# A change to a kernel

A Trainium2 kernel in raw Bass. Each change is traced through the code before it is run; then its result is given, and at the end why.

## The inputs

From the reference program:

~~~python
D_MODEL = 1024
BATCH = 1
SEQ = 256
DEPTH = 2
CHUNK = 64
Q_BLOCK = 128
PLE_DIM = 256
D_FF = 2816
CONV_DIM = 512
CONV_GROUPS = 8
CONV_K = 3
N_HEADS = 8
NOPE_DIM = 128
ROPE_DIM = 64
V_DIM = 128
Q_LORA = 384
KV_LORA = 256
ROPE_THETA = 10000.0
EPS = 1e-6
QK_DIM = NOPE_DIM + ROPE_DIM
ATTN_SCALE = QK_DIM ** -0.5
IN_SPLITS = (CONV_DIM, CONV_DIM, CONV_DIM, Q_LORA, KV_LORA, ROPE_DIM, D_MODEL, D_MODEL)
IN_COLS = sum(IN_SPLITS)
HEAD_DIM = 64
ATTN_WIDTH = D_MODEL // 2
ATTN_HEADS = ATTN_WIDTH // HEAD_DIM
KV_HEADS = 2
GROUP = ATTN_HEADS // KV_HEADS
IDX_HEADS = 16
IDX_DIM = 64
INDEX_TOPK = 256
CONV_WIDTH = D_MODEL // 4
CONV_KERNEL = 31
POOL_WIDTH = D_MODEL // 4
POOL_GROUPS = 4
POOL_GROUP_DIM = POOL_WIDTH // POOL_GROUPS
POOL_WINDOWS = (2, 4, 8, 16)
POOL_PAD = max(POOL_WINDOWS)
MIX_WIDTH = ATTN_WIDTH + CONV_WIDTH + POOL_WIDTH
D_FF_2 = 4 * D_MODEL
ROPE_THETA_2 = 500000.0
ROPE_DIM_2 = HEAD_DIM // 4
MAX_POS_OFFSET = 1024
NORM_EPS = 1e-6
LN_EPS = 1e-5
def setup_inputs(seed=0):
    out = dict(first_inputs(seed))
    for name, value in second_inputs(seed + 1).items():
        if name != "x":
            out[name + "_2"] = value
    return out
def setup_inputs(seed=0):
    import zlib
    import numpy as np
    out = dict(_drawn_inputs(seed))
    spreads = {}
    factors = {'q_norm': 3.255, 'kv_norm': 2.881, 'conv_ln_b_2': 4.396}
    for name, (base, spread) in spreads.items():
        noise = np.random.default_rng([zlib.crc32(name.encode()), seed]).standard_normal(out[name].shape)
        drawn = base * np.exp(spread * noise) if base else spread * noise
        out[name] = __import__('jax').numpy.asarray(drawn.astype(out[name].dtype))
    for name, factor in factors.items():
        out[name] = (out[name] * factor).astype(out[name].dtype)
    return out
~~~

## The kernel

This version passes the check below. Parts that the changes do not touch are left out, as marked.

~~~python
import math
from contextlib import ExitStack
import numpy as np
import concourse.bass as bass
from concourse import mybir
F32 = mybir.dt.float32
F32R = mybir.dt.float32r
I32 = mybir.dt.int32
ALU = mybir.AluOpType
ACT = mybir.ActivationFunctionType
AX_X = mybir.AxisListType.X
P = 128
T = 256
TB = T // P
D = 1024
KD = D // P
NB = KD // 2
DEPTH = 2
F_FF = 2816
FF_STEPS = F_FF // 256
F_MLP = 4096
MLP_STEPS = F_MLP // 256
# ... lines 23 to 35 left out
CONV = 512
HEADS = 8
PAIRS = HEADS // 2
QK_DIM = 192
SCALE1 = QK_DIM ** -0.5
IN_B, IN_C, IN_V, IN_Q, IN_GC, IN_GM = 0, 512, 1024, 1536, 2240, 3264
# ... lines 42 to 67 left out
def ffn_chunks(up, down, steps, before_last=()):
# ... lines 69 to 71 left out
    for j in range(1, steps):
        out += ups(j) + [(down, (j - 1) * 256, 2, 0, D)]
    return out + list(before_last) + [(down, (steps - 1) * 256, 2, 0, D)]
def mlp_chunks(up, down, steps):
# ... lines 76 to 78 left out
    for j in range(3, steps):
        out += one(j) + [(down, (j - 3) * 256, 2, 0, D)]
    return out + [(down, j * 256, 2, 0, D) for j in range(steps - 3, steps)]
def chunks_1():
    out = ffn_chunks("ffn1_w_gu", "ffn1_w_down", FF_STEPS)
    out += [("w_in", 0, KD, IN_Q + i * 256, 256) for i in range(3)]
    out += [("w_in", 0, KD, at, 256) for at in CVB]
    conv_gate = [("w_in", 0, KD, IN_GC + i * 256, 256) for i in range(4)]
# ... lines 87 to 95 stand in the diff
    out += [("w_ple_gate", 0, KD, i * 256, 256) for i in range(4)]
    return out
def chunks_2():
# ... lines 99 to 101 left out
    out += [("w_out_2", row, 2, 0, D) for row in (768, 0, 256)]
    out += [("conv_pw_2", 0, 2, 0, 256)]
    out += [("w_out_2", 512, 2, 0, D)]
    out += mlp_chunks("w_up_2", "w_down_2", MLP_STEPS)
    out += [("ple_proj_2", 0, 2, 0, D)]
# ... lines 107 to 119 left out
    for block, layer in ALL:
        if CHUNK_AT[block, layer] <= at < CHUNK_AT[block, layer] + len(CHUNKS[block]):
            return (block, layer), at - CHUNK_AT[block, layer]
# ... lines 123 to 129 stand in the diff
G1 = F2 + 34
QK2, A2, G2_IN, KV2, P2, Q2, PW2, M2 = 0, 2, 3, 7, 8, 9, 14, 16
QI2 = (None, 4, 5, 6)
# ... lines 133 to 139 left out
U1 = dict(f1=0, a=22, b=25, c=32, e=33, w=84, vec=88, p=89, f2=90, proj=112, gate=116)
UNITS1 = 120
def e_units():
# ... lines 143 to 152 stand in the diff
    out["gc", 0] = U1["c"]
    assert at == U1["w"]
    return out
UE = e_units()
# ... lines 157 to 171 left out
    def __init__(self, sem, one, two, tokens=0, before=0, between=0):
        self.sem, self.tokens = sem, tokens
# ... lines 174 to 179 left out
    def after(self, here, event):
        block, layer = here
        names = self.names.get(block)
        n = names.index(event) if names is not None and isinstance(event, (str, tuple)) else event
        value = self.tokens + self.base[block] + n + 1
        return layer * self.per[block] + value if block in (1, 2) else value
    def at(self, here, event):
        return self.sem, self.after(here, event)
    def event(self, here, name):
        names = self.names[here[0]]
        at = self.made[here[0]]
        assert at // len(names) == here[1] and names[at % len(names)] == name, (name, at)
        self.made[here[0]] += 1
        return self.sem
# ... lines 194 to 205 left out
def build(nc, ins, out):
    with ExitStack() as ctx:
# ... lines 208 to 232 left out
        fa = sb("fa", [P, 7704])
# ... lines 234 to 257 left out
        lat = cut(fa, 0, 6, T)
        lat_sq = cut(fa, 2048, 5, T)
        merged = cut(fa, 0, KD, T)
        smla = cut(fa, 2048, KD, T)
        bg = cut(fa, 4096, 4, T)
        cg = cut(fa, 5120, 4, T)
# ... lines 264 to 275 stand in the diff
        yh, yl = cut(ra, 8192, 4, T), cut(ra, 9216, 4, T)
        vh, vl = cut(ra, 4608, 2, TB, T), cut(ra, 5632, 2, TB, T)
        preh, prel = ra[:, 6656:6912], ra[:, 6912:7168]
# ... lines 279 to 303 left out
        py = cut(fa, 5788, 2, T)
# ... lines 305 to 321 left out
        x_sb = cut(fa, 0, TB, D)
        rot = fa[:, 6400:6656]
        turns = cut(fa, 6656, 2, T)
        out_sb = cut(fa, 0, TB, D)
# ... lines 326 to 339 left out
        unit_ready = Signal(semaphore("unit_ready"), UNITS1, UNITS2, before=4)
        unit_taken = Taken([semaphore(f"unit_taken{i}") for i in range(WORK)], UNITS1, UNITS2, before=4)
        acc_step = Signal(semaphore("acc_step"), 2 * (FF_STEPS - 1) + PAIRS - 1, 3 + MLP_STEPS - 1)
# ... lines 343 to 359 left out
                            ["pre", "var", "mixpost", "mlppre", "mlppost"], between=1)
        spread_ready = Signal(semaphore("spread_ready"), 0, ["mixpost", "mlppost"])
        silu_ready = Signal(semaphore("silu_ready"), 2 * FF_STEPS, 0)
# ... lines 363 to 371 stand in the diff
        part_1 += [("merged", b) for b in range(NB)] + ["p"]
        part_2 = ["poolw", "kit", ("qit", 0), ("qit", 1), ("qit", 2), ("qit", 3), "v", "kd", "kt", ("qt", 0), ("qt", 1), "pooly"]
        part_2 += [("pt", 0), "pool"] + [("pt", hd) for hd in range(1, 6)] + ["ota", ("pt", 6), ("pt", 7), "otb", "ly", "pw", "p"]
        part_hi = Signal(semaphore("part_hi"), part_1, part_2)
        part_lo = Signal(semaphore("part_lo"),
                         ["krpre", "lat", "kr", "y"] + [("rope", hp) for hp in range(PAIRS)]
                         + [("merged", b) for b in range(NB)],
                         ["poolw", "pooly", "ly"])
        vec_out = Signal(semaphore("vec_out"),
# ... lines 381 to 426 left out
        def release(here, c):
            block = here[0]
            if block == 1:
                for f, u, first in ((F1, U1["f1"], 0), (F2, U1["f2"], FF_STEPS - 1 + PAIRS - 1)):
                    if f <= c < f + 32 or (f, c) == (F1, F1 + 32) or (f, c) == (F2, F2 + 33):
# ... lines 432 to 435 left out
                        if c >= f + 32:
                            return acc_done, NB - 1 + (0 if f == F1 else 2 * NB)
                        j, kind = divmod(c - f + 1, 3)
                        if kind == 2:
                            return acc_step, first + j - 1
# ... lines 441 to 443 left out
                if c < B1:
                    return unit_ready, U1["a"] + c - A1
                if c < B1 + 2:
                    return unit_ready, U1["b"] + c - B1
                if c < C1:
                    return unit_ready, U1["b"] + 1 + c - B1
                if c == C1:
                    return unit_ready, U1["c"]
                if c < W1:
# ... lines 453 to 461 stand in the diff
                    return unit_ready, U1["w"] + c - W1
                return unit_ready, U1["gate"] + c - G1
# ... lines 464 to 470 left out
            if c < M2:
                return acc_step, c - WO2_POOL
            if c < G2:
                for j in range(MLP_STEPS):
                    if c == up_chunk(j):
                        return unit_ready, U2["up", j]
                    if c == down_chunk(j):
                        return (acc_step, 3 + j) if j < MLP_STEPS - 1 else (acc_done, 2 * NB - 1)
# ... lines 479 to 497 left out
        def _(sp):
# ... lines 499 to 544 left out
            for layer in range(DEPTH):
                here = (2, layer)
                sp.wait_ge(part_lo.sem, part_lo.after(here, -part_lo.per[2]))
# ... lines 548 to 569 left out
        def _(gp):
# ... lines 571 to 579 left out
            for layer in range(DEPTH):
# ... lines 581 to 592 left out
                gp.wait_ge(vec_out.sem, vec_out.after(here, "glu"))
# ... lines 594 to 619 left out
        def _(act):
            def split_hi(here, c):
# ... lines 622 to 628 left out
                if permuted(here, c):
# ... lines 630 to 632 left out
                    act.activation(dst[:, :, 256:384].rearrange("p k (h n) -> p k h n", h=2), src[:, :, :, 128:192],
                                   ACT.Copy).then_inc(hi_done.sem, 1)
                    return
                _, _, tiles, _, cols = chunk_shape(here, c)
                act.activation(w_hi[:, s, 0:tiles * cols], raw[:, r, 0:tiles * cols], ACT.Copy).then_inc(hi_done.sem, 1)
            def next_hi(here, c):
                if CHUNK_AT[here] + c + LEAD < N_ALL:
                    split_hi(here, c + LEAD)
# ... lines 641 to 659 left out
            def make_scale_std(here, first):
# ... lines 661 to 663 left out
                act.activation(std_col, sums[:, 1, 0:TB], ACT.Sqrt, scale=1.0 / D, bias=eps).then_inc(col_ready.sem, 1)
                act.activation(std[:, 0, :], sums[:, 0, :], ACT.Sqrt, scale=1.0 / D, bias=eps).then_inc(
# ... lines 666 to 674 left out
            def hi_of_unit(here, unit, name, dst, src):
                act.wait_ge(unit_ready.sem, unit_ready.after(here, unit))
                act.activation(dst, src, ACT.Copy).then_inc(part_hi.event(here, name), 1)
            def ffn(here, f, u, name, use, third=None, after_std=None):
# ... lines 679 to 687 left out
                def hid_hi(j):
                    act.wait_ge(hid_ready.sem, hid_ready.after(here, e + j))
                    if j >= 2:
                        act.wait_ge(acc_step.sem, acc_step.after(here, release(here, f + 3 * j - 2)[1]))
                    act.activation(hh[:, j % 2, :, :], hid[:, j % 2, :, :], ACT.Copy).then_inc(hh_ready.sem, 1)
# ... lines 693 to 695 left out
                for j in range(1, FF_STEPS):
# ... lines 697 to 711 left out
            act.activation(w_hi[:, 0, 0:CH // 2], raw[:, 0, 0:CH // 2], ACT.Copy).then_inc(first_hi, 1)
            for layer in range(DEPTH):
                here = (1, layer)
                if layer == 0:
                    act.wait_ge(vec_ready.sem, 2)
                    norm_hi(here, 0, V1_FFN1, lambda b: (h_new, b - NB), squares=False, banks=(0,))
                    act.activation(w_hi[:, 0, CH // 2:], raw[:, 0, CH // 2:], ACT.Copy).then_inc(hi_done.sem, 1)
# ... lines 719 to 724 left out
                    act.activation(rot_r[:, :, :], rot.rearrange("p (a b) -> p a b", a=2), ACT.Copy).then_inc(start_sin, 1)
                ffn(here, F1, U1["f1"], "ffn1", 0, None if layer else rope_tables)
                norm_hi(here, 1, V1_MIX, lambda b: (acc_taken, b), banks=(0,))
                next_hi(here, F1 + 32)
                norm_hi(here, 1, V1_MIX, lambda b: (acc_taken, b), banks=range(1, NB))
                next_hi(here, A1)
                make_std(here, "mix")
                for i in range(1, 3):
                    next_hi(here, A1 + i)
                act.wait_ge(*unit_taken.at(here, U1["a"] + 2))
                act.activation(lat_sq, lat[:, 0:5, :], ACT.Square).then_inc(sq_ready.sem, 1)
                act.activation(krph, lat[:, 5, :], ACT.Copy).then_inc(part_hi.event(here, "krpre"), 1)
                next_hi(here, B1)
                next_hi(here, B1 + 1)
# ... lines 739 to 742 left out
                act.wait_ge(vec_out.sem, vec_out.after(here, "latn"))
                for k in range(5):
                    last = act.activation(lath[:, k, :], lat[:, k, :], ACT.Copy, scale=column(here, V1_QN + k))
                last.then_inc(part_hi.event(here, "lat"), 1)
                act.wait_ge(vec_out.sem, vec_out.after(here, "krsum"))
                act.activation(ka[0:64, 0, 0, :], kr1[0:64, :], ACT.Copy)
# ... lines 749 to 762 stand in the diff
                        u = UE[f"pt{hd}", hp]
                        hi_of_unit(here, u, (f"pt{hd}", hp), pth[:, hd, :], bank(u)[:, 0:384])
                def output_hi(hp):
                    hi_of_unit(here, UE["o", hp], ("o", hp), oh, bank2(UE["o", hp]))
# ... lines 767 to 787 stand in the diff
                            last = act.activation(p_sb[:, hd, a:a + n], s_sb[:, hd, a:a + n], ACT.Exp,
# ... lines 789 to 798 stand in the diff
                next_hi(here, c)
                act.activation(smla, smla, ACT.Sigmoid).then_inc(act_out.event(here, "gmla"), 1)
                next_hi(here, c + 1)
                for b in range(NB):
                    if b == NB - 1:
                        conv_gate(3)
                    act.wait_ge(vec_out.sem, vec_out.after(here, ("merged", b)))
                    act.activation(mh[:, 2 * b:2 * b + 2, :], merged[:, 2 * b:2 * b + 2, :], ACT.Copy).then_inc(
                        part_hi.event(here, ("merged", b)), 1)
# ... lines 808 to 815 left out
                for i in range(4):
                    act.wait_ge(unit_ready.sem, unit_ready.after(here, U1["proj"] + i))
                    act.activation(pp[:, 2 * i:2 * i + 2, :], bank2(U1["proj"] + i), ACT.Copy).then_inc(
# ... lines 819 to 826 left out
                def next_layer(b):
                    if layer == 0:
                        norm_hi((1, 1), 0, V1_FFN1, lambda b: (h_new, b - NB), banks=(b,))
                    else:
                        act.wait_ge(h_new.sem, h_new.after(mid, b - NB))
                        for k in (2 * b, 2 * b + 1):
                            act.activation(xh[:, k, :], h[:, k, :], ACT.Copy, scale=joint[:, k:k + 1]).then_inc(xh_ready.sem, 1)
# ... lines 834 to 852 left out
            for layer in range(DEPTH):
# ... lines 854 to 857 left out
                act.activation(pwh[:, :, :], pw[:, :, :], ACT.Copy).then_inc(part_hi.event(here, "poolw"), 1)
                def rows_of(unit, rope, slot):
                    act.wait_ge(*vec_out.at(here, ("rope", rope)))
# ... lines 861 to 868 left out
                def some_taps(n):
                    for j in [taps_left.pop(0) for _ in range(n)]:
                        if j == 1:
                            act.wait_ge(*vec_out.at(here, "glu"))
# ... lines 873 to 885 left out
                def pe_taps():
                    act.wait_ge(*pe_taps_done.at(here, 0))
                    act.wait_ge(*tap_added.at(here, LAST_TAP - 3))
                    act.activation(taps[(LAST_TAP - 1) % 3], acc[:, 3, :].rearrange("p (a t) -> p a t", a=2),
                                   ACT.Copy).then_inc(taps_made.sem, 1)
                def index_queries(c):
                    hi_of_unit(here, U2["qit", c], ("qit", c), qih[:, c % 2, :, :], bank2(U2["qit", c]))
                act.wait_ge(*vec_out.at(here, ("rope", "qk")))
                for tb in range(TB):
# ... lines 895 to 897 left out
                    act.activation(tm[:, 0, tb, :], bank(unit)[:, 0:256], ACT.Copy, scale=rstd_col[:, tb:tb + 1]).then_inc(
# ... lines 899 to 908 left out
                act.activation(kb[64:128, 0, 2, :], bank(U2["kit"])[64:128, 0:T], ACT.Copy).then_inc(part_hi.event(here, "kit"), 1)
# ... lines 910 to 931 left out
                act.wait_ge(*vec_out.at(here, ("rope", "kv")))
# ... lines 933 to 935 left out
                last.then_inc(part_hi.event(here, "v"), 1)
# ... lines 937 to 941 left out
                last.then_inc(part_hi.event(here, "kd"), 1)
# ... lines 943 to 953 left out
                act.activation(kb[64:128, 0, 0:2, :], bank2(U2["kt"])[64:128, :, :], ACT.Copy).then_inc(part_hi.event(here, "kt"), 1)
# ... lines 955 to 958 left out
                act.activation(pyh, py, ACT.Copy).then_inc(part_hi.event(here, "pooly"), 1)
                some_taps(2)
                def exps(hd):
                    act.wait_ge(*vec_out.at(here, ("max", hd)))
# ... lines 963 to 967 left out
                def output(hd):
                    u = U2["out", hd]
                    act.wait_ge(*unit_ready.at(here, u))
                    act.wait_ge(*vec_out.at(here, ("rinv", hd)))
                    for tb in range(TB):
                        last = act.activation(ot[hd // 4][:, tb, hd % 4 * 64:hd % 4 * 64 + 64], bank(u)[:, tb * 64:tb * 64 + 64],
                                              ACT.Copy, scale=exp_rinv[:, 2 * hd + tb:2 * hd + tb + 1])
                    last.then_inc(unit_taken.of(u), 1)
                exps(0)
                some_taps(1)
                for hd in range(HEADS):
# ... lines 979 to 984 left out
                    if hd == 0:
# ... lines 986 to 990 left out
                        last.then_inc(part_hi.event(here, "pool"), 1)
# ... lines 992 to 1001 left out
                    if hd == 6:
                        act.wait_ge(*vec_out.at(here, "centred"))
# ... lines 1004 to 1012 left out
                act.wait_ge(*vec_out.at(here, "lnorm"))
# ... lines 1014 to 1018 left out
                act.activation(lyh, ln_s, ACT.Copy).then_inc(part_hi.event(here, "ly"), 1)
# ... lines 1020 to 1030 left out
                act.activation(token_std, bank(U2["mix"])[:, 0:TB], ACT.Sqrt, scale=1.0 / D, bias=eps_col).then_inc(
# ... lines 1032 to 1036 left out
                for j in range(MLP_STEPS):
                    if j + 1 < MLP_STEPS:
                        next_hi(here, up_chunk(j + 1))
                    if j >= 2:
                        next_hi(here, down_chunk(j - 2))
                        act.wait_ge(*acc_step.at(here, 3 + j - 2))
                    act.wait_ge(hid_ready.sem, hid_ready.after(here, j))
                    act.activation(hh[:, j % 2, :, :], hid[:, j % 2, :, :], ACT.Copy).then_inc(hh_ready.sem, 1)
# ... lines 1045 to 1052 left out
                act.activation(token_std, sums[:, 0, 0:TB], ACT.Sqrt, scale=1.0 / D, bias=eps_col).then_inc(
                    std_ready.event(here, "mlppost"), 1)
                for i in range(4):
                    act.wait_ge(unit_ready.sem, unit_ready.after(here, U2["proj", i]))
                    act.activation(pp2[:, 2 * i:2 * i + 2, :], bank2(U2["proj", i]), ACT.Copy).then_inc(
# ... lines 1058 to 1087 left out
            act.activation(out_sb[:, 1, 768:1024], bank(U2["gate", 0])[:, 0:T], ACT.Copy).then_inc(out_last, 1)
        @block_ctx.vector
        def _(v):
# ... lines 1091 to 1110 left out
            def next_lo(here, c):
                if CHUNK_AT[here] + c + LEAD < N_ALL:
                    split_lo(here, c + LEAD)
            def lo_part(here, name, dst, src, hi):
                v.wait_ge(part_hi.sem, part_hi.after(here, name))
                v.tensor_tensor(dst, src, hi.bitcast(F32), ALU.subtract).then_inc(part_lo.event(here, name), 1)
            def lo_of_unit(here, unit, name, dst, src, hi):
                v.wait_ge(part_hi.sem, part_hi.after(here, name))
# ... lines 1119 to 1121 left out
            def taken(here, unit):
                v.wait_ge(*unit_taken.at(here, unit))
# ... lines 1124 to 1190 left out
            def masked_scores(here, unit, slot, s, bias, scale, name, how=ALU.add):
# ... lines 1192 to 1198 left out
                last.then_inc(vec_out.event(here, ("max", name)), 1)
            def normalised(here, slot, p, name):
# ... lines 1201 to 1205 left out
                last.then_inc(vec_out.event(here, ("prob", name)), 1)
# ... lines 1207 to 1237 left out
            for layer in range(DEPTH):
# ... lines 1239 to 1253 left out
                ffn(here, F1, U1["f1"], "ffn1", 0, (1, V1_MIX), third=None if layer else rope_angles)
                next_lo(here, A1)
                make_rstd(here, "mix")
                for i in range(3):
                    scaled(here, U1["a"] + i, lat[:, 2 * i:2 * i + 2, :])
                    if i:
                        next_lo(here, A1 + i)
                lo_part(here, "krpre", krpl, lat[:, 5, :], krph)
                v.tensor_tensor(kr1, lat[:, 5, :], cos1, ALU.mult)
                chain(here, v.memset(z[:, :, 0:2], 0.0))
                scaled(here, U1["b"], cg[:, 0:2, :])
                next_lo(here, B1)
                scaled(here, U1["b"] + 1, cg[:, 2:4, :])
                next_lo(here, B1 + 1)
                ready(here, U1["b"] + 2)
                v.tensor_tensor(kr2, bank(U1["b"] + 2)[:, 0:T], sin1, ALU.mult).then_inc(
                    unit_taken.of(U1["b"] + 2), 1)
                taken(here, U1["b"] + 2)
                chain(here, v.tensor_tensor(kr1, kr1, kr2, ALU.add))
# ... lines 1273 to 1276 left out
                v.tensor_tensor(lat[:, 0:3, :], lat[:, 0:3, :], over(std[:, 0, :], 3), ALU.mult)
                v.tensor_tensor(lat[:, 3:5, :], lat[:, 3:5, :], over(rstd[:, 1, :], 2), ALU.mult).then_inc(
                    vec_out.event(here, "latn"), 1)
                v.tensor_copy(small[:, 0:1], kr1[:, 0:1]).then_inc(vec_out.event(here, "krsum"), 1)
                v.wait_ge(part_hi.sem, part_hi.after(here, "lat"))
                for k in range(5):
                    last = v.scalar_tensor_tensor(latl[:, k, :], lat[:, k, :], column(here, V1_QN + k),
                                                  lath[:, k, :].bitcast(F32), ALU.mult, ALU.subtract)
                last.then_inc(part_lo.event(here, "lat"), 1)
                v.wait_ge(part_hi.sem, part_hi.after(here, "kr"))
                v.tensor_tensor(ka[0:64, 1, 0, :], kr1[0:64, :], ka[0:64, 0, 0, :].bitcast(F32), ALU.subtract)
                v.tensor_tensor(kb[64:128, 1, 0, :], kr1[0:64, :], ka[0:64, 0, 0, :].bitcast(F32), ALU.subtract).then_inc(
                    part_lo.event(here, "kr"), 1)
                for i in range(2, 4):
                    t = 2 * i - 4
                    scaled(here, U1["b"] + 1 + i, z[:, t:t + 2, 2:2 + T])
                    taken(here, U1["b"] + 1 + i)
                    chain(here, v.tensor_tensor(z[:, t:t + 2, 2:2 + T], z[:, t:t + 2, 2:2 + T], cg[:, t:t + 2, :], ALU.mult))
                    next_lo(here, B1 + i)
                for j in range(3):
                    for t in range(4):
                        w = column(here, V1_CONV + 4 * j + t)
                        if j == 0:
                            last = v.tensor_scalar(cg[:, t, :], z[:, t, 0:T], w, None, ALU.mult)
                        else:
                            last = v.scalar_tensor_tensor(cg[:, t, :], z[:, t, j:j + T], w, cg[:, t, :], ALU.mult, ALU.add)
                    chain(here, last)
                for i in range(4, 6):
# ... lines 1305 to 1313 stand in the diff
                    v.wait_ge(act_out.sem, act_out.after(here, ("gconv", i)))
# ... lines 1315 to 1322 stand in the diff
                    if i == 0:
                        v.wait_ge(act_out.sem, act_out.after(here, ("gconv", 0)))
                        v.tensor_tensor(merged[:, 0:2, :], gcb[:, 0, :, :], bank2(u), ALU.mult).then_inc(unit_taken.of(u), 1)
                    else:
                        v.tensor_copy(merged[:, 2 * i:2 * i + 2, :], bank2(u)).then_inc(unit_taken.of(u), 1)
                c = E1
# ... lines 1329 to 1335 left out
                for hp in range(PAIRS):
                    u = UE["qn", hp]
                    lo_of_unit(here, u, ("qn", hp), qnl, bank2(u), qnh)
# ... lines 1339 to 1351 stand in the diff
                    taken(here, u)
# ... lines 1353 to 1382 stand in the diff
                conv_gate(2)
                next_lo(here, c)
                def merged_lo(b):
                    lo_part(here, ("merged", b), ml[:, 2 * b:2 * b + 2, :], merged[:, 2 * b:2 * b + 2, :],
                            mh[:, 2 * b:2 * b + 2, :])
                v.wait_ge(act_out.sem, act_out.after(here, "gmla"))
                for b in range(NB):
# ... lines 1390 to 1393 left out
                    if b == NB - 1:
                        conv_gate_in(3)
                        merged_lo(b - 1)
                        conv_gate(3)
                    v.tensor_tensor(merged[:, 2 * b:2 * b + 2, :], merged[:, 2 * b:2 * b + 2, :], mt[:, b, :, :],
                                    ALU.add).then_inc(vec_out.event(here, ("merged", b)), 1)
# ... lines 1400 to 1427 left out
                taken(here, U1["vec"])
# ... lines 1429 to 1439 left out
                taken(here, U1["proj"] + 3)
# ... lines 1441 to 1471 left out
            for layer in range(DEPTH):
                here = (2, layer)
                def rope(view, heads, name):
# ... lines 1475 to 1481 left out
                    v.tensor_tensor(view[:, :, :, 0:16], a, b, ALU.add).then_inc(vec_out.event(here, ("rope", name)), 1)
# ... lines 1483 to 1508 left out
                def values_lo():
                    v.wait_ge(part_hi.sem, part_hi.after(here, "kd"))
# ... lines 1511 to 1533 left out
                v.wait_ge(part_hi.sem, part_hi.after(here, "poolw"))
# ... lines 1535 to 1539 left out
                v.wait_ge(part_hi.sem, part_hi.after(here, "kit"))
# ... lines 1541 to 1545 left out
                v.tensor_tensor(yp[:, :, PAD2:], av, gv, ALU.mult).then_inc(vec_out.event(here, "glu"), 1)
# ... lines 1547 to 1558 left out
                def keys_lo():
                    v.wait_ge(part_hi.sem, part_hi.after(here, "kt"))
# ... lines 1561 to 1597 left out
                for hd in range(HEADS):
# ... lines 1599 to 1603 left out
                    if hd == 0:
                        v.wait_ge(part_hi.sem, part_hi.after(here, "pool"))
# ... lines 1606 to 1620 left out
                    if hd == 6:
# ... lines 1622 to 1624 left out
                        v.wait_ge(*vec_out.at(here, "centred"))
# ... lines 1626 to 1629 left out
                v.tensor_tensor(ln_t, ln_t, over(scale_row, 2), ALU.mult).then_inc(vec_out.event(here, "lnorm"), 1)
# ... lines 1631 to 1740 left out
        def _(pe):
# ... lines 1742 to 1762 left out
            def project(here, c, unit, depth=KD, cols=256, x=None, first=0, n=2):
                x = x or (xh, xl)
                free(here, unit)
                w = weights(here, c)
                for m in range(n):
                    last = product(bank2(unit)[:, m, :], [(columns(w, k * cols + (first + m) * P), tiles(x, everything, k, everything))
                                                          for k in range(depth)])
                last.then_inc(unit_ready.sem, 1)
# ... lines 1771 to 1820 left out
            def accumulate(here, c, x, done=None, first=False, banks=range(NB)):
# ... lines 1822 to 1829 left out
                if done is None and NB - 1 in banks:
                    last.then_inc(acc_step.sem, 1)
            def hidden(p):
                return hh[:, p, :, :], hl[:, p, :, :]
            def ffn(here, f, u, n, name, use, before_last=None):
# ... lines 1835 to 1865 left out
                pe.wait_ge(hl_ready.sem, hl_ready.after(here, e + FF_STEPS - 1))
# ... lines 1867 to 1881 left out
            for layer in range(DEPTH):
                here = (1, layer)
                ffn(here, F1, U1["f1"], 0, "ffn1", 0)
                pair(here, A1, (U1["a"], U1["a"] + 1), normed(here, 1), "mix", 1)
                project(here, A1 + 2, U1["a"] + 2)
                project(here, B1, U1["b"])
                project(here, B1 + 1, U1["b"] + 1)
                unit = U1["b"] + 2
                free(here, unit)
                pe.wait_ge(part_lo.sem, part_lo.after(here, "krpre"))
# ... lines 1892 to 1898 left out
                for i in range(2, 6):
                    project(here, B1 + i, unit - 1 + i)
                project(here, C1, U1["c"])
                def probs(hp):
                    for hd in range(2):
                        u = UE[f"pt{hd}", hp]
                        free(here, u)
                        pe.wait_ge(vec_out.sem, vec_out.after(here, ("prob", 2 * hp + hd)))
# ... lines 1907 to 1909 left out
                def output(hp):
                    u = UE["o", hp]
                    free(here, u)
                    for hd in range(2):
                        pe.wait_ge(*unit_taken.at(here, UE[f"pt{hd}", hp]))
                        values = [(vh[:, hp % 2, kt, hd * P:hd * P + P], vl[:, hp % 2, kt, hd * P:hd * P + P]) for kt in range(TB)]
                        product(bank2(u)[:, hd, :], [(values[0], (pth[:, hd, 0:T], ptl[:, hd, 0:T]))], stop=False)
                        last = product(bank2(u)[:, hd, P:T], [(values[1], (pth[:, hd, T:384], ptl[:, hd, T:384]))], start=False)
                    last.then_inc(unit_ready.sem, 1)
                pe.wait_ge(part_lo.sem, part_lo.after(here, "lat"))
                latent = (lath, latl)
                c = E1
                for hp in range(PAIRS):
                    project(here, c, UE["qn", hp], depth=3, cols=384, x=latent)
                    project(here, c, UE["qr", hp], depth=3, cols=384, x=latent, first=2, n=1)
# ... lines 1925 to 1934 left out
                    pe.wait_ge(*unit_taken.at(here, UE["qr", hp]))
# ... lines 1936 to 1942 left out
                              tuple(part[:, k * 512:k * 512 + 512].rearrange("p (h n) -> p h n", h=2)[:, :, P:2 * P] for part in w))
                             for k in range(2)])
# ... lines 1945 to 1958 stand in the diff
                    for hd in range(2):
                        u = UE[f"sc{hd}", hp]
                        free(here, u)
                        kr = (ka, kb)[hd]
                        for tb, at in ((0, 0), (1, P)):
                            n, queries = P * (tb + 1), slice(tb * P, tb * P + P)
                            last = product(bank(u)[:, at:at + n],
                                           [((qnh[:, hd, queries], qnl[:, hd, queries]), (knh[:, hd, 0:n], knl[:, hd, 0:n])),
                                            ((qrh[:, queries], qrl[:, queries]), (kr[:, 0, 0, 0:n], kr[:, 1, 0, 0:n]))])
                        last.then_inc(unit_ready.sem, 1)
                    if hp:
                        if hp == 1:
# ... lines 1971 to 1979 stand in the diff
                accumulate(here, c + 1, (oh, ol), done=1)
                project(here, c + 2, UE["gc", 3])
                def merged_rows(k):
                    pe.wait_ge(part_lo.sem, part_lo.after(here, ("merged", k // 2)))
                pair(here, W1, (U1["w"], U1["w"] + 1), merged_rows, x=(mh, ml))
                for i in range(2, 4):
                    project(here, W1 + i, U1["w"] + i, x=(mh, ml))
# ... lines 1987 to 2003 left out
                def embedding():
                    pe.wait_ge(*unit_taken.at(here, U1["p"]))
                    for i in range(4):
                        project(here, P1, U1["proj"] + i, depth=2, cols=D, x=(ph, pl), first=2 * i)
                ffn(here, F2, U1["f2"], 2, "ffn2", 2, embedding)
                pair(here, G1, (U1["gate"], U1["gate"] + 1), normed(here, 3), "ple", 3, x=(gh, gl))
                for i in range(2, 4):
                    project(here, G1 + i, U1["gate"] + i, x=(gh, gl))
            for layer in range(DEPTH):
# ... lines 2013 to 2070 left out
                pe.wait_ge(*part_hi.at(here, "kd"))
# ... lines 2072 to 2084 left out
                pe.wait_ge(*vec_out.at(here, "glu"))
# ... lines 2086 to 2105 left out
                def output(hd):
                    u = U2["out", hd]
                    free(here, u)
                    pe.wait_ge(*unit_taken.at(here, U2["pt", hd]))
                    slot, g = hd % 2, hd // 4
                    values = [(vp[:, 0, kt, g, 64:128], vp[:, 1, kt, g, 64:128]) for kt in range(TB)]
                    product(bank(u)[:, 0:64], [((pt2h[:, slot, 0:P], pt2l[:, slot, 0:P]), values[0])])
                    last = product(bank(u)[:, 64:128], [((pt2h[:, slot, P:T], pt2l[:, slot, P:T]), values[0]),
                                                        ((pt2h[:, slot, T:384], pt2l[:, slot, T:384]), values[1])])
                    last.then_inc(unit_ready.sem, 1)
# ... lines 2116 to 2128 left out
                for hd in range(HEADS):
# ... lines 2130 to 2146 left out
                    if hd == 0:
                        pe.wait_ge(*part_lo.at(here, "poolw"))
                        pe.wait_ge(*part_lo.at(here, "pooly"))
# ... lines 2150 to 2172 left out
                pe.wait_ge(*part_lo.at(here, "ly"))
# ... lines 2174 to 2303 left out
~~~

## The check

Each version is built for the chip and then run in the instruction-level simulator with its race detector on. The run must end, and the outputs must be finite and agree with the reference within bounds. A version can fail by a data race, a semaphore race, a deadlock, NaN or inf, wrong values, a read of memory that it has not written, or a refusal by the build. The simulator fills memory that was never written with NaN and refuses most reads of bytes that still belong to an earlier tile.

## Change 1, to the kernel above

~~~diff
--- before.py
+++ after.py
@@ -87,9 +87,12 @@
     out += conv_gate[:1]
     for hp in range(PAIRS):
         out += [("w_uq", 0, 3, hp * 384, 384), ("w_ukv", 0, 2, hp * 512, 512)]
-        out += [] if hp else [("w_conv_out", 0, CONV // P, i * 256, 256) for i in range(4)]
         out += [("w_in", 0, KD, IN_GM + hp * 256, 256)]
-        out += [("w_mla_out", (hp - 1) * 256, 2, 0, D)] if hp else conv_gate[1:2]
+        if hp:
+            out += [("w_mla_out", (hp - 1) * 256, 2, 0, D)]
+            continue
+        conv_out = [("w_conv_out", 0, CONV // P, i * 256, 256) for i in range(4)]
+        out += conv_out[:2] + conv_gate[1:2] + conv_out[2:]
     out += [conv_gate[2], ("w_mla_out", (PAIRS - 1) * 256, 2, 0, D), conv_gate[3]]
     out += [("w_o", 0, KD, i * 256, 256) for i in range(4)]
     out += ffn_chunks("ffn2_w_gu", "ffn2_w_down", FF_STEPS, [("w_ple_proj", 0, 2, 0, D)])
@@ -123,7 +126,8 @@
 def chunk_shape(here, c):
     (block, _), c = owner(here, c)
     return CHUNKS[block][c]
-F1, A1, B1, C1, E1, D1 = 0, 33, 36, 42, 43, 45
+F1, A1, B1, C1, E1 = 0, 33, 36, 42, 43
+D1, GC1, E2 = (E1 + 3, E1 + 4, E1 + 6, E1 + 7), E1 + 5, E1 + 8
 W1 = 66
 F2 = W1 + 4
 P1 = F2 + 32
@@ -143,10 +147,10 @@
     names = []
     for hp in range(PAIRS):
         names += [(name, hp) for name in ("qn", "qr", "k", "rot", "v")]
-        names += [("pt0", hp - 1), ("pt1", hp - 1)] if hp else [("d", i) for i in range(4)]
+        names += [("pt0", hp - 1), ("pt1", hp - 1)] if hp else []
         names += [("gm", hp)]
-        names += [("o", hp - 1)] if hp else []
-        names += [("sc0", hp), ("sc1", hp)] + ([] if hp else [("gc", 1)])
+        names += [("o", hp - 1)] if hp else [("d", 0), ("d", 1)]
+        names += [("sc0", hp), ("sc1", hp)] + ([] if hp else [("gc", 1), ("d", 2), ("d", 3)])
     names += [("pt0", PAIRS - 1), ("pt1", PAIRS - 1), ("o", PAIRS - 1), ("gc", 2), ("gc", 3)]
     at = U1["e"] + len(names)
     out = {name: U1["e"] + i for i, name in enumerate(names)}
@@ -264,12 +268,11 @@
         z = cut(fa, 6144, 4, 258)
         s_sb = cut(fa, 4096, 2, 384)
         p_sb = cut(fa, 4864, 2, 384)
-        t1 = fa[:, 5632:5888]
-        t2 = fa[:, 5888:6144]
         gcb = cut(fa, 6144, 2, 2, T)
         mt = cut(fa, 4096, NB, 2, T)
         kr1 = fa[:, 7176:7432]
         kr2 = fa[:, 7432:7688]
+        t1, t2 = kr1, kr2
         lath, latl = cut(ra, 0, 5, T), cut(ra, 1280, 5, T)
         qnh, qnl = cut(ra, 2560, 2, T), cut(ra, 3072, 2, T)
         knh, knl = cut(ra, 3584, 2, T), cut(ra, 4096, 2, T)
@@ -363,9 +366,9 @@
         hid_ready = Signal(semaphore("hid_ready"), 2 * FF_STEPS, MLP_STEPS)
         hh_ready = Signal(semaphore("hh_ready"), 2 * FF_STEPS, MLP_STEPS)
         hl_ready = Signal(semaphore("hl_ready"), 2 * FF_STEPS, MLP_STEPS)
-        part_1 = ["krpre", "lat", "kr", "y"]
+        part_1 = ["krpre", "lat", "kr"]
         for hp in range(PAIRS):
-            part_1 += [("qn", hp), ("qr", hp), ("k", hp), ("v", hp)]
+            part_1 += [("qn", hp), ("qr", hp), ("k", hp), ("v", hp)] + ([] if hp else ["y"])
             part_1 += [("pt0", hp - 1), ("pt1", hp - 1)] if hp else []
             part_1 += [("rope", hp)] + ([("o", hp - 1)] if hp else [])
         part_1 += [("pt0", PAIRS - 1), ("pt1", PAIRS - 1), ("o", PAIRS - 1)]
@@ -453,9 +456,9 @@
                     kinds = []
                     for hp in range(PAIRS):
                         kinds += [(unit_ready, UE[name, hp]) for name in ("qr", "v")]
-                        kinds += [] if hp else [(unit_ready, UE["d", i]) for i in range(4)]
                         kinds += [(unit_ready, UE["gm", hp])]
-                        kinds += [(acc_step, FF_STEPS - 1 + hp - 1) if hp else (unit_ready, UE["gc", 1])]
+                        kinds += [(acc_step, FF_STEPS - 1 + hp - 1)] if hp else [
+                            (unit_ready, UE[name]) for name in (("d", 0), ("d", 1), ("gc", 1), ("d", 2), ("d", 3))]
                     kinds += [(unit_ready, UE["gc", 2]), (acc_done, 2 * NB - 1), (unit_ready, UE["gc", 3])]
                     return kinds[c - E1]
                 if c < W1 + 4:
@@ -749,14 +752,11 @@
                 act.activation(kb[64:128, 0, 0, :], kr1[0:64, :], ACT.Copy).then_inc(part_hi.event(here, "kr"), 1)
                 for i in range(2, 6):
                     next_hi(here, B1 + i)
-                act.wait_ge(vec_out.sem, vec_out.after(here, "y"))
-                act.activation(yh, cg, ACT.Copy).then_inc(part_hi.event(here, "y"), 1)
+                next_hi(here, C1)
                 def conv_gate(i):
                     act.wait_ge(*unit_taken.at(here, UE["gc", i]))
                     act.activation(gcb[:, i % 2, :, :], gcb[:, i % 2, :, :], ACT.Sigmoid).then_inc(
                         act_out.event(here, ("gconv", i)), 1)
-                next_hi(here, C1)
-                conv_gate(0)
                 c = E1
                 def probs_hi(hp):
                     for hd in range(2):
@@ -767,21 +767,26 @@
                 for hp in range(PAIRS):
                     hi_of_unit(here, UE["qn", hp], ("qn", hp), qnh, bank2(UE["qn", hp]))
                     hi_of_unit(here, UE["qr", hp], ("qr", hp), preh, bank(UE["qr", hp])[:, 0:T])
-                    next_hi(here, c)
+                    if hp:
+                        next_hi(here, c)
                     hi_of_unit(here, UE["k", hp], ("k", hp), knh, bank2(UE["k", hp]))
                     hi_of_unit(here, UE["v", hp], ("v", hp), vh[:, hp % 2, :, :], bank2(UE["v", hp]))
                     if hp:
                         probs_hi(hp - 1)
+                    else:
+                        act.wait_ge(vec_out.sem, vec_out.after(here, "y"))
+                        act.activation(yh, cg, ACT.Copy).then_inc(part_hi.event(here, "y"), 1)
+                        next_hi(here, c)
+                        conv_gate(0)
                     next_hi(here, c + 1)
                     act.wait_ge(vec_out.sem, vec_out.after(here, ("ropesum", hp)))
                     act.activation(qrh, t1, ACT.Copy).then_inc(part_hi.event(here, ("rope", hp)), 1)
-                    if not hp:
-                        for i in range(4):
-                            next_hi(here, D1 + i)
-                        c += 4
                     if hp:
                         output_hi(hp - 1)
                     next_hi(here, c + 2)
+                    if not hp:
+                        next_hi(here, c + 3)
+                        next_hi(here, c + 4)
                     for hd in range(2):
                         act.wait_ge(vec_out.sem, vec_out.after(here, ("max", 2 * hp + hd)))
                         for tb, (a, n) in enumerate(((0, P), (P, T))):
@@ -789,10 +794,15 @@
                                                   bias=small[:, 8 + 2 * hd + tb:9 + 2 * hd + tb],
                                                   accum_out=small[:, 16 + 2 * hd + tb:17 + 2 * hd + tb])
                         last.then_inc(act_out.event(here, ("exp", 2 * hp + hd)), 1)
-                    if not hp:
+                    if hp:
+                        next_hi(here, c + 3)
+                        c += 4
+                    else:
+                        next_hi(here, c + 5)
                         conv_gate(1)
-                    next_hi(here, c + 3)
-                    c += 4
+                        next_hi(here, c + 6)
+                        next_hi(here, c + 7)
+                        c = E2
                 probs_hi(PAIRS - 1)
                 output_hi(PAIRS - 1)
                 conv_gate(2)
@@ -1305,9 +1315,8 @@
                     scaled(here, U1["b"] + 1 + i, bg[:, 2 * i - 8:2 * i - 6, :])
                     if i == 4:
                         next_lo(here, B1 + i)
-                taken(here, U1["b"] + 6)
                 next_lo(here, B1 + 5)
-                v.tensor_tensor(cg, cg, bg, ALU.mult).then_inc(vec_out.event(here, "y"), 1)
+                next_lo(here, C1)
                 def conv_gate_in(i):
                     scaled(here, UE["gc", i], gcb[:, i % 2, :, :])
                 def conv_gate(i):
@@ -1315,8 +1324,6 @@
                     chain(here, v.tensor_tensor(merged[:, 2 * i:2 * i + 2, :], merged[:, 2 * i:2 * i + 2, :],
                                                 gcb[:, i % 2, :, :], ALU.mult))
                 conv_gate_in(0)
-                lo_part(here, "y", yl, cg, yh)
-                next_lo(here, C1)
                 def conv_out(i):
                     u = UE["d", i]
                     ready(here, u)
@@ -1339,13 +1346,12 @@
                     u = UE["qr", hp]
                     v.wait_ge(part_hi.sem, part_hi.after(here, ("qr", hp)))
                     v.tensor_tensor(prel, bank(u)[:, 0:T], preh.bitcast(F32), ALU.subtract)
-                    if not hp:
-                        v.wait_ge(part_lo.sem, part_lo.after(here, "y"))
                     v.tensor_tensor(t1, bank(u)[:, 0:T], cos1, ALU.mult).then_inc(unit_taken.of(u), 1)
-                    if hp == 1:
-                        next_lo(here, c - 1)
                     u = UE["k", hp]
                     lo_of_unit(here, u, ("k", hp), knl, bank2(u), knh)
+                    if not hp:
+                        taken(here, U1["b"] + 6)
+                        v.tensor_tensor(cg, cg, bg, ALU.mult).then_inc(vec_out.event(here, "y"), 1)
                     u = UE["rot", hp]
                     ready(here, u)
                     v.tensor_tensor(t2, bank(u)[:, 0:T], sin1, ALU.mult).then_inc(unit_taken.of(u), 1)
@@ -1353,30 +1359,37 @@
                     v.tensor_tensor(t1, t1, t2, ALU.add).then_inc(vec_out.event(here, ("ropesum", hp)), 1)
                     u = UE["v", hp]
                     lo_of_unit(here, u, ("v", hp), vl[:, hp % 2, :, :], bank2(u), vh[:, hp % 2, :, :])
+                    if not hp:
+                        lo_part(here, "y", yl, cg, yh)
                     next_lo(here, c)
                     if hp:
                         probs_lo(hp - 1)
                     next_lo(here, c + 1)
                     lo_part(here, ("rope", hp), qrl, t1, qrh)
-                    if not hp:
-                        for i in range(4):
-                            conv_out(i)
-                            next_lo(here, D1 + i)
-                        c += 4
                     scaled(here, UE["gm", hp], smla[:, 2 * hp:2 * hp + 2, :])
                     if hp:
                         output_lo(hp - 1)
+                    else:
+                        next_lo(here, c + 2)
+                        for i in range(2):
+                            conv_out(i)
+                            next_lo(here, c + 3 + i)
                     for hd in range(2):
                         masked_scores(here, UE[f"sc{hd}", hp], hd, s_sb, mask1, SCALE1, 2 * hp + hd)
-                    next_lo(here, c + 2)
+                    next_lo(here, c + 2 if hp else c + 5)
                     for hd in range(2):
                         normalised(here, hd, p_sb, 2 * hp + hd)
-                    if not hp:
+                    if hp:
+                        next_lo(here, c + 3)
+                        c += 4
+                    else:
                         conv_gate_in(1)
+                        next_lo(here, c + 6)
+                        for i in range(2, 4):
+                            conv_out(i)
+                        next_lo(here, c + 7)
                         conv_gate(1)
-                    else:
-                        next_lo(here, c + 3)
-                    c += 4
+                        c = E2
                 probs_lo(PAIRS - 1)
                 output_lo(PAIRS - 1)
                 conv_gate_in(2)
@@ -1945,14 +1958,15 @@
                     last.then_inc(unit_ready.sem, 1)
                     if hp:
                         probs(hp - 1)
+                    project(here, c + 2, UE["gm", hp])
+                    def conv_out(i):
+                        project(here, D1[i], UE["d", i], depth=CONV // P, x=(yh, yl))
+                    if hp:
+                        output(hp - 1)
                     else:
                         pe.wait_ge(part_lo.sem, part_lo.after(here, "y"))
-                        for i in range(4):
-                            project(here, D1 + i, UE["d", i], depth=CONV // P, x=(yh, yl))
-                        c += 4
-                    project(here, c + 2, UE["gm", hp])
-                    if hp:
-                        output(hp - 1)
+                        for i in range(2):
+                            conv_out(i)
                     pe.wait_ge(*unit_taken.at(here, UE["k", hp]))
                     pe.wait_ge(part_lo.sem, part_lo.after(here, "kr"))
                     pe.wait_ge(part_lo.sem, part_lo.after(here, ("rope", hp)))
@@ -1971,9 +1985,12 @@
                             acc_free(here, "qkv")
                         pe.wait_ge(*unit_taken.at(here, UE["o", hp - 1]))
                         accumulate(here, c + 3, (oh, ol), first=hp == 1)
+                        c += 4
                     else:
-                        project(here, c + 3, UE["gc", 1])
-                    c += 4
+                        project(here, GC1, UE["gc", 1])
+                        for i in range(2, 4):
+                            conv_out(i)
+                        c = E2
                 probs(PAIRS - 1)
                 halves(here, c, UE["gc", 2], lambda: output(PAIRS - 1))
                 pe.wait_ge(*unit_taken.at(here, UE["o", PAIRS - 1]))
~~~

### Trace

1. The hunks in order.
 - `chunks_1`: block 0 of the latent section becomes uq, ukv, gm, d0, d1, gc1, d2, d3.
 - Constants: `D1` becomes a tuple; `GC1` and `E2` are new.
 - `e_units`: the "d" units move.
 - Views: `t1, t2 = kr1, kr2`, leaving fa 5632..6144.
 - `part_1`: "y" moves behind `("v", 0)`.
 - `release`: `kinds` is reordered.
 - ACT: the `yh` copy, `conv_gate(0)` and the `next_hi` calls move.
 - DVE: the y product, `yl`, `conv_out` and the `next_lo` calls move; a `part_lo` "y" wait goes.
 - PE: d0 and d1 follow gm; d2 and d3 follow gc1.

2. Do chunk numbers agree? E1 = 43 gives uq 43, ukv 44, gm 45, d0 46, d1 47, gc1 48, d2 49, d3 50. `D1` = (46, 47, 49, 50), `GC1` = 48 and `E2` = 51 match. Blocks 1 to 3 take 51..54, 55..58 and 59..62; the tail is 63, 64, 65, and W1 = 66. In `kinds`, block 0 yields qr, v, gm, d0, d1, gc1, d2, d3: eight entries in chunk order. In the last trip PE uses c+3 = 62, then c = 63 for gc2. These close.

3. Do unit numbers agree with PE's order? `names` for hp = 0 gives qn 33, qr 34, k 35, rot 36, v 37, gm 38, d0 39, d1 40, sc0 41, sc1 42, gc1 43, d2 44, d3 45. There were 13 before and there are 13 now, so `assert at == U1["w"]` holds. PE issues exactly that order, and `unit_ready` counts alike. For hp = 1, qn is 46, then pt0, pt1, gm, o, sc0, sc1; PE runs `probs`, gm, `output`, then scores, which fits.

4. Do the named events keep list order? ACT at hp = 0 makes qn, qr, k, v, y, rope, which is the new `part_1`. DVE's `part_lo` order stays krpre, lat, kr, y, rope. For `vec_out`, y still precedes `("ropesum", 0)`: it sits after the k residual and before the rot product. For `act_out`, gconv0, exp0, exp1, gconv1 keep their relative order. The lists for `vec_out` and `act_out` are partly left out, but no relative order changed.

5. Are chunk splits sequential? ACT calls B1+2..B1+5, C1, then 43, 44, 45, 46, 47, 48, 49, 50, then 51. DVE calls B1+4, B1+5, C1, 43, 44, 45, 46, 47, 48, 49, 50, then 51. The old late `next_lo(here, c - 1)` at hp = 1 was call 50; with it removed, `c + 7` in block 0 makes that call. No chunk is skipped or doubled.

6. Does aliasing t1 to kr1 destroy live data? kr1 occupies 7176..7432 and kr2 7432..7688; z ends at 6144 + 1032 = 7176, so nothing adjacent is touched. The readers of kr1 are ACT's `ka` and `kb` copies and DVE's two subtractions before "kr". DVE writes t1 only after waiting `part_hi` `("qr", 0)`, a later event on ACT than "kr", so the ACT reads have finished. DVE's own reads precede in its queue, with the waits of `chain` calls between them and the write of t1. For hp = 1, t1 is rewritten after `lo_part(("rope", 0))`, which waited for ACT's `qrh` copy. Closed.

7. Does cg survive until y? cg spans 5120..6144. The old t1 and t2 lay inside it, and the removed "y" wait guarded that; the alias removes the overlap. `p_sb` (4864..5632) also overlaps cg and bg, but ACT writes it after `("max", 0)`, which DVE signals after both the product and `yl`; ACT's own `yh` read is earlier. `s_sb` (4096..4864) lies on bg, which DVE reads earlier. The bg writes are covered by `taken(here, U1["b"] + 6)`, moved with the product. `yl` waits on `part_hi` "y", which itself followed `vec_out` "y". Closed.

8. Can `yh` and `yl` (ra 8192..10240) be overwritten before d2 and d3 read them? The views for `pth`, `oh` and `qrh` are left out. `qrh` was already written while the d products could be running. `pth` is first written after `unit_ready` of pt0, block 0, which PE issues after d3. The Trainium skill's TensorE page states that MATMULs start and complete in program order, so those reads precede it. Nothing printed conflicts.

9. Is there a cycle through banks? The number `WORK` is defined on a line left out; take 4. PE's free needs are: rot 36 needs gc0 32, taken by `conv_gate_in(0)`; v needs qn; gm needs qr; d0 needs k; d1 needs rot; sc0 needs v; sc1 needs gm; gc1 needs d0; d2 needs d1; d3 needs sc0; qn1 46 needs sc1. DVE takes gc0, qn, qr, k, rot, v, gm, d0, d1, sc0, sc1, gc1, d2, d3: exactly unit order, so every other count works similarly and the per-bank semaphore counts stay ordered.

10. Is there a cycle through the weight splits? `LEAD` is defined on a line left out. The old DVE called `next_lo(43)` only after v, whose chunk is 44, so the passing code implies LEAD of at least 2; ACT's delayed `next_hi(43)` is then harmless. d0 (46) needs at most splits up to call 44, both made before any wait on d0. ACT's calls 46 and 47 wait for gm and d0, before the maxima. PE reaches d0 after `part_lo` "y", which DVE makes before `next_lo(43)`. DVE's call 48 waits for d1, whose weights are split by call 44 and which needs no exponentials. Call 49 waits for gc1, split by call 45. No cycle appears.

11. Are the conv gates right? `conv_out(0)` needs gconv0; ACT signals it before waiting on ropesum. `conv_gate(1)` reads merged 2:4 after `conv_out(1)` wrote it. The Trainium skill's VectorE page warns that a pipeline drain alone does not make a same-engine read-after-write safe. Here d2 reuses d1's bank under WORK 4, so PE's `free` awaited d1's completion, and DVE waited for d2. gcb slot 0 is overwritten by gc2 much later; slot 1 is gated after `act_out` gconv1. gcb lies on z, whose readers finish on DVE before `conv_gate_in(0)`. Merged (0..2048) lies on lat; the "lat" parts were completed earlier.

12. Shapes are unchanged and every operand keeps its engine. The riskiest new access is the t1 write over kr1, closed by `v.wait_ge(part_hi.sem, part_hi.after(here, ("qr", hp)))`. Next is the late cg product, closed by the move of t1 out of cg and by the order y before max. No fault stands in the printed lines. The residual risk lies in left-out uses of `D1`, `WORK` and the ra layout. The forecast is a pass.

Verdict before the run: it passes the check (chance of passing: 84 in 100).

### Result

The version passed the check. It also gave the right result on a Trainium2 chip.

## Why change 1 passed

A near version deadlocked:

~~~text
DeadlockException: Deadlock detected!
simulate(): machine quiescent with 53 timeline(s) still parked — deadlock:
  core 0 I-1090: parked on SemWait { wait: SyncWait { sync_type: semaphore, id: 133, ant_name: Some("vec_out"), wait_mode: sem_ge_imm, wait_value: Some(56), wait_reg: None }, receive_overhead_ns: 8 }
  core 0 I-1619: parked on SemWait { wait: SyncWait { sync_type: semaphore, id: 109, ant_name: Some("unit_taken3"), wait_mode: sem_ge_imm, wait_value: Some(13), wait_reg: None }, receive_overhead_ns: 8 }
[cut]
~~~

From that version to this one:

~~~diff
--- before.py
+++ after.py
@@ -799,7 +799,8 @@
                         c += 4
                     else:
+                        next_hi(here, c + 5)
                         conv_gate(1)
-                        for i in range(5, 8):
-                            next_hi(here, c + i)
+                        next_hi(here, c + 6)
+                        next_hi(here, c + 7)
                         c = E2
                 probs_hi(PAIRS - 1)
~~~

The easiest place to break is the tail of trip 0, where ACT and DVE wait on each other. With `c` = 43, DVE runs `next_lo(here, c + 2 if hp else c + 5)`, call 48, before `conv_gate_in(1)`, whose `scaled` takes the gc1 unit. ACT's `conv_gate(1)` first executes `act.wait_ge(*unit_taken.at(here, UE["gc", i]))`, so it needs that take. The low split of a chunk needs its high split; the body of `split_lo` is left out, but `lo_part` shows the pattern. ACT must therefore issue `next_hi(here, c + 5)` before `conv_gate(1)`, as this version does.

The near version ran `conv_gate(1)` first and made calls 48, 49 and 50 only in the later `for i in range(5, 8):`. ACT then waited for gc1 to be taken, while DVE stood in call 48 waiting for ACT. The message fits this: one timeline is parked on `unit_taken3`, likely ACT's wait, and one on `vec_out`, likely a consumer behind the stalled DVE. It names no engine, and 53 timelines are parked. The deciding rule, that each engine's waits run in program order, comes from the code's order.

The trace in hindsight. The forecast was right. Step 10 was the nearest to deciding, but it only partly reached the cause: it followed call 48 on DVE to d1 and wrote "No cycle appears", without testing that ACT makes call 48 before `conv_gate(1)`. No conclusion of a step is false, but step 6's list of the readers of kr1 is incomplete: it leaves out `v.tensor_copy(small[:, 0:1], kr1[:, 0:1])`, which does no harm, since waits of `chain` calls stand between it and the write of t1 in DVE's own queue. Recounted: chunks 43 to 50 and 51 to 62, units 33 to 45, z ending at 7176, and call 50 as the removed `next_lo(here, c - 1)`. Steps 9 and 11 rest on a guess that `WORK` is 4, step 10 on a bound for `LEAD`, and step 8 on ra views that are left out. The pass settles those doubts for the simulator, and the chip run gave the right result.

To carry over. When chunk splits are reordered across two engines, check for each paired call that the engine making the high split issues it before any wait on a unit that the other engine takes only after its low split.
